# A change to a kernel

A Trainium2 kernel in Tile. Each change is traced through the code before it is run; then its result is given, and at the end why.

## The inputs

From the reference program:

~~~python
D_MODEL = 1024
BATCH = 1
SEQ = 128
DEPTH = 2
DEC_BATCH = 1
DEC_SEQ = 1024
PAST_LEN = 256
GRID_W = 64
GROUP_W = D_MODEL // 4
HEAD_DIM = 64
MLA_HEADS = GROUP_W // HEAD_DIM
MLA_NOPE = 64
MLA_ROPE = 32
MLA_VDIM = HEAD_DIM
MLA_KV_RANK = 128
MLA_QK = MLA_NOPE + MLA_ROPE
SWA_HEADS = GROUP_W // HEAD_DIM
SWA_KV_HEADS = 2
SWA_HD = HEAD_DIM
SWA_WINDOW = 128
SWA_BLOCK = 128
GDN_HEADS = GROUP_W // HEAD_DIM
GDN_DK = HEAD_DIM
GDN_DV = HEAD_DIM
GDN_CONV = 3
GDN_CHUNK = 64
HY_WIDTH = GROUP_W
HY_ORDER = 2
HY_CONV = 3
HY_BANDS = 8
HY_EMB = 1 + 2 * HY_BANDS
HY_FF = 64
D_FF = 4 * D_MODEL
Q_BLOCK = 128
ROPE_BASE = 10000.0
EPS = 1e-6
F32 = jnp.float32
IN_SIZES = (MLA_HEADS * MLA_QK, MLA_KV_RANK, MLA_ROPE,
            SWA_HEADS * SWA_HD, SWA_KV_HEADS * SWA_HD, SWA_KV_HEADS * SWA_HD,
            GDN_HEADS * (2 * GDN_DK + GDN_DV), GDN_HEADS * GDN_DV, 2 * GDN_HEADS, 2 * GDN_HEADS,
            (HY_ORDER + 1) * HY_WIDTH)
IN_COLS = sum(IN_SIZES)
~~~

The reference program's inputs, by name, type and shape:

~~~text
x_prompt: float32 [1, 128, 1024]
x_sample: float32 [1, 1024, 1024]
cache_mla_ckv: float32 [1, 2, 256, 128]
cache_mla_kpe: float32 [1, 2, 256, 32]
cache_swa_k: float32 [1, 2, 256, 2, 64]
cache_swa_v: float32 [1, 2, 256, 2, 64]
state_gdn: float32 [1, 2, 2, 4, 64, 64]
c: float32 [1, 1024]
c_ctx: float32 [1024]
w_ada: float32 [2, 1024, 6144]
b_ada: float32 [2, 6144]
g_pre_mix: float32 [2, 1024]
g_post_mix: float32 [2, 1024]
g_pre_mlp: float32 [2, 1024]
g_post_mlp: float32 [2, 1024]
w_in: float32 [2, 1024, 2864]
w_out: float32 [2, 1024, 1024]
mla_kv_norm: float32 [2, 128]
mla_w_ukv: float32 [2, 128, 512]
swa_sink: float32 [2, 4]
gdn_conv: float32 [2, 3, 768]
gdn_a_log: float32 [2, 2, 4]
gdn_dt_bias: float32 [2, 2, 4]
gdn_norm: float32 [2, 64]
hy_conv: float32 [2, 3, 768]
hy_w1: float32 [2, 17, 64]
hy_b1: float32 [2, 64]
hy_w2: float32 [2, 64, 64]
hy_b2: float32 [2, 64]
hy_w3: float32 [2, 64, 512]
hy_freq: float32 [2, 2, 64]
hy_decay: float32 [2, 512]
hy_bias: float32 [2, 2, 256]
mlp_w1: float32 [2, 1024, 4096]
mlp_w2: float32 [2, 4096, 1024]
~~~

## The kernel

This version passes the check below. Parts that the changes do not touch are left out, as marked.

~~~python
import contextlib
import itertools
import math
import numpy as np
import concourse.bass as bass
import concourse.bacc as bacc
import concourse.tile as tile
from concourse import mybir
from concourse.bass_utils import run_bass_kernel_spmd
F32 = mybir.dt.float32
F32R = mybir.dt.float32r
I32 = mybir.dt.int32
# ... lines 13 to 16 left out
D = 1024
DEPTH = 2
T = 1152
# ... lines 20 to 22 left out
NCH = ((0, 384), (384, 384), (768, 384))
def shape_constants():
# ... lines 25 to 28 left out
    same = (i[:, None] // 64) == (i[None, :] // 64)
# ... lines 30 to 43 left out
    def rope_rows(dim):
        co, si = angles(dim)
        C = np.repeat(co, 2, 1).T
        S = np.repeat(si, 2, 1).T * np.where(np.arange(dim) % 2 == 0, -1.0, 1.0)[:, None]
# ... lines 48 to 52 left out
    C = np.repeat(co, 2, 1)
    S = np.repeat(si, 2, 1) * np.where(np.arange(32) % 2 == 0, -1.0, 1.0)[None, :]
# ... lines 55 to 67 left out
    for k1 in range(7):
# ... lines 69 to 82 left out
def cols_in(w_in):
# ... lines 84 to 91 left out
    A = [o["gqkv"][k * 128:(k + 1) * 128] for k in range(6)]
# ... lines 93 to 95 left out
    B = np.concatenate([o["ga"], o["gb"], o["kpe"]])
    wa = w_in[:, :, np.concatenate(A)].reshape(DEPTH, 8, 128, 22, 128).transpose(0, 3, 2, 1, 4)
    wb = w_in[:, :, B].reshape(DEPTH, 8, 128, 48).transpose(0, 2, 1, 3)
# ... lines 99 to 136 left out
class Trunk:
    def __init__(self, tc, I, O, dbg=None, stop=None):
        self.tc, self.nc, self.I, self.O = tc, tc.nc, I, O
# ... lines 140 to 146 left out
    def W(self, shape=(T,), dt=F32, name="w", tag=None):
        tag = tag or self.small
        return self.pw[tag].tile([128] + list(shape), dt, tag=tag, name=self.nm(name))
    def H(self, shape=(512,), dt=F32, name="h", tag="H"):
        return self.pw[tag].tile([128] + list(shape), dt, tag=tag, name=self.nm(name))
    def P(self, shape=(512,), name="ps", tag="P"):
        return self.pp[tag].tile([128] + list(shape), F32, tag=tag, name=self.nm(name))
    def S(self, shape, name, bufs=2, dt=F32, p=128):
        return self.psm.tile([p] + list(shape), dt, tag=name, name=self.nm(name), bufs=bufs)
    def C(self, shape, name, src=None):
# ... lines 157 to 167 left out
    def mm3(self, out, l, r, start, stop):
        m = self.mm
        m(out, l[0], r[0], start, False)
        m(out, l[0], r[1], False, False)
        m(out, l[1], r[0], False, stop)
    def tr(self, out, in_):
        p = in_.shape[0]
        self.nc.tensor.transpose(out, in_, self.ident[:p, :p])
# ... lines 176 to 178 left out
    def load_rows(self, src, name, tag):
        hi = self.W((1024,), F32R, name + "h", tag[0])
        lo = self.W((1024,), F32R, name + "l", tag[1])
# ... lines 182 to 187 left out
    def load_cols(self, src, name):
        parts = []
        for q in range(2):
            st = self.H((4, 128), name=name, tag="T")
            self.nc.sync.dma_start(out=st, in_=src[:, 4 * q:4 * q + 4])
            hi = self.H((4, 128), F32R, name + "h", "L")
            self.nc.scalar.copy(out=hi, in_=st)
            parts.append((hi, self.lo_of(self.H((4, 128), F32R, name + "l", "L"), st, hi)))
        return lambda k: [x[:, k % 4] for x in parts[k // 4]]
# ... lines 197 to 200 left out
    def rsqrt_small(self, out, ss, scale, eps=EPS):
# ... lines 202 to 224 left out
        M, hi = 1.5 * 2 ** 23, 0.693359375
# ... lines 226 to 239 left out
                tc.tile_pool(name="small", bufs=1) as self.psm, \
# ... lines 241 to 249 left out
    def consts(self):
        I, nc = self.I, self.nc
# ... lines 252 to 271 left out
        for i in range(2):
            st = self.H(name="krs")
            nc.vector.memset(st, 1.0 - i)
            for a, n in ((0, 512), (512, 512), (1024, 384)):
                kr = self.H(dt=F32R, name="kr")
                nc.scalar.copy(out=kr[0:4, :n], in_=st[0:4, :n])
                nc.sync.dma_start(out=self.krow[i:i + 1, a:a + n], in_=kr[0:1, :n].bitcast(F32))
                for l in range(DEPTH):
# ... lines 280 to 283 left out
        self.gscr = self.dram((DEPTH, 6, 128, T), "gscr")
        self.uscr = self.dram((DEPTH, 3, 9, 128, 256), "uscr")
        self.zscr = self.dram((DEPTH, 2, 128, T), "zscr")
        self.oscr = self.dram((DEPTH, 8, 128, T), "oscr")
        self.hscr = self.dram((DEPTH, 2, 7, 128, 512), "hscr")
        self.hpscr = self.dram((DEPTH, 97, 2, 512), "hpscr")
        self.mod = [self.C((3, 8, 2, 2), f"mod{l}") for l in range(DEPTH)]
        self.gvec = {}
        for n in ("g_pre_mix", "g_post_mix", "g_pre_mlp", "g_post_mlp"):
            for l in range(DEPTH):
                self.gvec[n, l] = self.C((8,), f"{n}{l}", I[n][l])
        self.bada = [self.C((48,), f"bada{l}", I["b_ada"][l]) for l in range(DEPTH)]
        self.grow = self.dram((DEPTH, 2, 2, 8, 128), "grow")
        self.AB = [self.C((2, 8, 2), f"ab{l}") for l in range(DEPTH)]
    def ada(self, l, g):
        nc = self.nc
        ps = self.P(name="ada")
        for kt in range(8):
            for h in range(4):
                w = self.H(name="wada", tag="T")
                nc.sync.dma_start(out=w, in_=self.I["w_ada"][l, kt, :, g * 2048 + h * 512:g * 2048 + (h + 1) * 512])
                self.mm(ps[32 * h:32 * h + 32, :], self.cst[:, kt], w, kt == 0, kt == 7)
            yield
        row = self.H(name="adarow")
        nc.scalar.copy(out=row, in_=ps)
        pt = self.P((4, 2, 2, 32), name="adat")
        for b in range(4):
            self.tr(pt[:, b], row[:, b * 128:(b + 1) * 128])
        for half in range(2):
            o = self.mod[l][:, g, half * 4:half * 4 + 4]
            b = self.bada[l].rearrange("p (g s h b) -> p g s h b", g=3, s=2, h=2)[:, g, :, half].rearrange("p s b -> p b s")
            nc.vector.tensor_tensor(out=o, in0=pt[:, :, :, half, 0:2], in1=bc(b, 2), op=ALU.add)
        yield
    def sec(self, l, s):
        return self.mod[l][:, s // 2, :, s % 2]
    def pre_scale(self, l, which):
        A = self.AB[l][:, which]
        sc = self.sec(l, 1 + 3 * which)
        g = self.gvec["g_pre_mix" if which == 0 else "g_pre_mlp", l]
        self.nc.vector.scalar_tensor_tensor(out=A, in0=sc, scalar=1.0, in1=bc(g, 2), op0=ALU.add, op1=ALU.mult)
        return A, self.sec(l, 3 * which)
    def gate_rows(self, l, which):
        nc = self.nc
        g = self.gvec["g_post_mix" if which == 0 else "g_post_mlp", l]
        gc = self.S((2, 8), "gc", 1)
        nc.vector.tensor_tensor(out=gc.rearrange("p c k -> p k c"), in0=self.sec(l, 2 + 3 * which), in1=bc(g, 2), op=ALU.mult)
        pt = self.P((128,), "gr")
        self.tr(pt[:16], gc.rearrange("p c k -> p (c k)"))
        r = self.S((128,), "rowS", 1)
        nc.scalar.copy(out=r[:16], in_=pt[:16])
        nc.sync.dma_start(out=self.grow[l, which].rearrange("c k d -> (c k) d"), in_=r[:16])
    def gate_tile(self, l, which, cond, tag):
        src = self.grow[l, which, cond].rearrange("k d -> (k d)").unsqueeze(0).broadcast_to([128, 1024])
        t = [self.H(name="gate", tag=tag) if tag in "TLH" else None for _ in range(2)]
# ... lines 338 to 343 left out
    def rstd_of(self, halves, name):
        nc = self.nc
        j = self.S((512,), "sqj", 1, BF16)
        ss = self.S((2,), name + "ss", 4)
        for n in range(2):
            nc.scalar.activation(out=j, in_=halves[n], func=AF.Square, accum_out=ss[:, n:n + 1])
        r = self.S((1,), name + "r", 4)
# ... lines 351 to 382 stand in the diff
            nc.vector.scalar_tensor_tensor(out=y[:, a + 1:b], in0=x[:, a:b - 1], scalar=w[:, 0:1], in1=y[:, a + 1:b],
                                           op0=ALU.mult, op1=ALU.add)
            nc.vector.scalar_tensor_tensor(out=y[:, a:b - 1], in0=x[:, a + 1:b], scalar=w[:, 2:3], in1=y[:, a:b - 1],
                                           op0=ALU.mult, op1=ALU.add)
    def proj_tile(self, l, j, hi, lo, sink):
        w = self.load_cols(self.I["wa"][l, j], "wa")
        for a, n in NCH:
            ps = self.P(name="pj")
            for k in range(8):
                self.mm3(ps[:, :n], w(k), [hi[k][:, a:a + n], lo[k][:, a:a + n]], k == 0, k == 7)
            sink(ps[:, :n], slice(a, a + n))
    def proj_raw(self, l, j, hi, lo, name):
        o = self.W(name=name)
        self.proj_tile(l, j, hi, lo, lambda ps, s: self.nc.scalar.copy(out=o[:, s], in_=ps))
        return o
    def proj_conv(self, l, j, hi, lo, cw, name):
        nc = self.nc
        x = self.proj_raw(l, j, hi, lo, name + "x")
# ... lines 401 to 404 left out
    def split_ps(self, ps, hi, lo):
        self.nc.scalar.copy(out=hi, in_=ps)
        self.nc.vector.tensor_tensor(out=lo, in0=ps, in1=hi.bitcast(F32), op=ALU.subtract)
    def rope_rows(self, x, tab):
        nc = self.nc
        C = self.W((1024,), name="rC")
        nc.sync.dma_start(out=C, in_=self.I[tab][0])
        S = self.W((1024,), name="rS")
# ... lines 413 to 416 left out
        nc.vector.tensor_tensor(out=x[:, :1024], in0=x[:, :1024], in1=C, op=ALU.mult)
        nc.vector.tensor_tensor(out=x[:, :1024], in0=x[:, :1024], in1=sh, op=ALU.add)
    def mla_keys(self, l, gab, ckv):
        nc, I = self.nc, self.I
# ... lines 421 to 432 left out
        nc.sync.dma_start(out=self.O["n_kpe"][0, l], in_=gab[:, 8, 16:48])
# ... lines 434 to 437 left out
        V.tensor_copy(out=kp[:, 10], in_=gab[:, 8, 16:48])
# ... lines 439 to 442 left out
        x = gab[:, 0:8, 16:48]
# ... lines 444 to 451 left out
        for i, n in enumerate(("w_uk", "w_uv")):
            st = self.H((256,), name=n)
            nc.sync.dma_start(out=st, in_=I[n][l])
            nc.scalar.copy(out=ws[:, i, 0], in_=st)
            self.lo_of(ws[:, i, 1], st, ws[:, i, 0])
        wk, wv = ([ws[:, i, j] for j in range(2)] for i in range(2))
        for m0, mn in ((0, 4), (4, 4), (8, 3)):
            n = mn * 128
            cols = slice(m0 * 128, m0 * 128 + n)
            pt = self.P((4, 128), "ct")
            for j in range(mn):
                m = m0 + j
                self.tr(pt[:, j], ckv[:, m] if m < 8 else cc[:, m - 8] if m < 10 else ckv[:, 8])
            c = [self.H((4, 128), F32R, "cT") for _ in range(2)]
            fl = lambda t: t.rearrange("p m t -> p (m t)")[:, :n]
            self.split_ps(fl(pt), fl(c[0]), fl(c[1]))
            pr = self.P((4, 128), "kpT")
            for j in range(mn):
                self.tr(pr[:32, j], kp[:, m0 + j])
            r = [self.H(dt=F32R, name="kr") for _ in range(2)]
# ... lines 472 to 475 left out
            for hp in range(2):
                ps = self.P(name="k")
                self.mm3(ps[:, :n], [w[:, 128 * hp:128 * hp + 128] for w in wk], [fl(x) for x in c], True, True)
                k = [self.H(dt=F32R, name="kk") for _ in range(2)]
# ... lines 480 to 483 left out
            for j in range(mn):
                ps = self.P((4, 64), "v")
                self.mm3(ps, [x[:, j] for x in c], wv, True, True)
# ... lines 487 to 490 left out
    def swa_values(self, l, svT):
        nc, I = self.nc, self.I
        def put(x, m0, mn):
            x = x.rearrange("p m (g d) -> p m g d", g=2)
            for g in range(2):
                v = self.H((4, 128), F32R, "sV")[:, :mn]
                nc.scalar.copy(out=v[:, :, 0:64], in_=x[:, :, g])
                nc.vector.tensor_tensor(out=v[:, :, 64:128], in0=x[:, :, g], in1=v[:, :, 0:64].bitcast(F32), op=ALU.subtract)
                nc.sync.dma_start(out=self.svscr[l, g, m0:m0 + mn].rearrange("m p c -> p m c"), in_=v.bitcast(F32))
        for m0, mn in ((0, 4), (4, 4), (8, 1)):
            pt = self.P((4, 128), "svt")
            for j in range(mn):
                self.tr(pt[:, j], svT[:, (m0 + j) * 128:(m0 + j + 1) * 128])
            put(pt[:, :mn], m0 if m0 < 8 else 10, mn)
            if m0 == 8:
                t = self.H((128,), name="nv")
                nc.scalar.copy(out=t, in_=pt[:, 0])
# ... lines 508 to 513 left out
        pt = self.P((2, 128), "ckT")
        for j in range(2):
            self.tr(pt[:, j], cv[:, 1, j])
        k = self.H((2, 256), F32R, "sKC")
        self.split_ps(pt.rearrange("p m t -> p (m t)"), k[:, 0], k[:, 1])
        for i in range(2):
            for g in range(2):
                nc.sync.dma_start(out=self.skscr[l, g, i, :, 1024:1280], in_=k[64 * g:64 * g + 64, i].bitcast(F32))
# ... lines 522 to 528 stand in the diff
        self.lo_of(el[:, :n], e[:, :n], eh[:, :n])
        for v, (dst, cols) in zip(V, sub or [(po[:, :n], slice(0, n))]):
            self.mm(dst, v, eh[:, cols], first, False)
            self.mm(dst, v, el[:, cols], False, last)
        return e
    def add_sum(self, acc, e):
        self.nc.gpsimd.tensor_tensor(out=acc, in0=acc, in1=e, op=ALU.add)
    def finish(self, parts, outs):
        nc = self.nc
        psd = self.P((8,), name="den")
        k = len(parts)
        for i, (o, acc, es) in enumerate(parts):
            for b in range(4):
                q = slice(128 * b, 128 * b + 128)
                d = psd[:, 4 * i + b:4 * i + b + 1]
                self.mm(d, acc[:, q], self.ones[:, 0:1], True, es is None)
                if es is not None:
                    self.mm(d, es[0:1, q], self.ones[0:1, 0:1], False, True)
        r = self.S((8,), "rden", 2)
        nc.vector.reciprocal(out=r[:, :4 * k], in_=psd[:, :4 * k])
        pb = self.P(name="rb")
        for i in range(k):
            for b in range(4):
                self.mm(pb[64 * i:64 * i + 64, 128 * b:128 * b + 128], r[:, 4 * i + b:4 * i + b + 1].broadcast_to([128, 64]), self.ident)
        o = parts[0][0]
        nc.vector.tensor_tensor(out=o[:64 * k], in0=o[:64 * k], in1=pb[:64 * k], op=ALU.mult)
        for dst, i, cols in outs:
            nc.sync.dma_start(out=dst, in_=o[64 * i:64 * i + 64, cols])
    def fold(self, po, o, i):
        t = self.H(name="oh", tag="L")
        a, b = slice(64 * i, 64 * i + 64), slice(64 - 64 * i, 128 - 64 * i)
        self.nc.scalar.copy(out=t[a], in_=po[b])
        self.nc.vector.tensor_tensor(out=o[a], in0=po[a], in1=t[a], op=ALU.add)
    def row_out(self, l, j, cols, n, at=0, dt=F32R):
        nc = self.nc
        pt = self.P((128,), "mT")
        self.tr(pt[:n], cols)
        r = self.S((128,), "rowS" if at else "mrow", 1, dt)
        nc.scalar.copy(out=r[:n], in_=pt[:n])
# ... lines 568 to 572 left out
    def mla_prep(self, l, h):
        nc = self.nc
        Q = [self.W(dt=F32R, name="Q", tag=self.big) for _ in range(2)]
        K = [self.W(dt=F32R, name="K", tag=self.big) for _ in range(2)]
        V = self.W((9, 128), F32R, name="VA", tag=self.big)
        E = self.H((3, 128), F32R, name="E")
        nc.sync.dma_start(out=Q[0][:96].bitcast(F32), in_=self.qscr[l, h, 0, 0:96])
# ... lines 580 to 582 left out
        nc.sync.dma_start(out=Q[1][:97].bitcast(F32), in_=self.qscr[l, h, 1])
        nc.sync.dma_start(out=V.bitcast(F32), in_=self.vascr[l, h, 0:9].rearrange("m p c -> p m c"))
        nc.sync.dma_start(out=E[:, 2].bitcast(F32), in_=self.vascr[l, h, 9])
        self.job = (Q, K, V, E)
        mx = self.S((8, 3), "mx", 2)
        yield
        for t in range(8):
            q = Q[0][:96, t * 128:t * 128 + 128]
# ... lines 591 to 601 left out
        nc.sync.dma_start(out=Q[0][96:97, 0:1024].bitcast(F32), in_=self.mscr[l, h:h + 1, 0:1024])
        yield
    def mla_main(self, l, h, job):
        Q, K, V, E = job
        o = self.H(name="o")
        parts = []
        for b in range(2):
            q = [x[:97, 512 * b:512 * b + 512] for x in Q]
            po = self.P(name="O")
            acc = None
            for m in range(10):
                k = [x[:97, m * 128:m * 128 + 128] if m < 9 else E[:97, i] for i, x in enumerate(K)]
                ps = self.P(name="ST")
                self.mm3(ps, k, q, True, True)
                e = self.weigh(ps, 512, 96 ** -0.5, [V[:, m] if m < 9 else E[:, 2]], po, m == 0, m == 9, acc)
                if acc is None:
                    acc = e
                else:
                    self.add_sum(acc, e)
                yield
            self.fold(po, o, b)
            parts.append((o, acc, None))
        oT = self.oscr[l, h // 2, 64 * (h % 2):64 * (h % 2) + 64]
        self.finish(parts, [(oT[:, 512 * b:512 * b + 512], b, slice(0, 512)) for b in range(2)])
        yield
    def mla_prompt(self, l):
        nc = self.nc
        s = slice(1024, T)
        Q, K = (self.W((2, 4, 128), F32R, name=n, tag=self.big) for n in "QK")
        Q, K = ([x[:, i] for i in range(2)] for x in (Q, K))
        V = self.H((4, 128), F32R, name="V")
        for i in range(2):
            nc.sync.dma_start(out=K[i][:97].bitcast(F32), in_=self.kscr[l, :, i, :, 1280:1408].rearrange("h r c -> r h c"))
            p = 96 + i
            nc.sync.dma_start(out=Q[i][:p].bitcast(F32), in_=self.qscr[l, :, i, 0:p, s].rearrange("h r c -> r h c"))
        nc.sync.dma_start(out=V.bitcast(F32), in_=self.vascr[l, :, 10].rearrange("h p c -> p h c"))
        ps = self.P((4, 128), name="S")
        for h in range(4):
            self.mm(ps[:, h], Q[0][:96, h], K[0][:96, h])
# ... lines 641 to 643 left out
        nc.sync.dma_start(out=Q[0][96:97].rearrange("p h c -> p (h c)").bitcast(F32), in_=self.mscr[l, 4:5, 0:512])
        yield
        ps = self.P((4, 128), name="ST")
        for h in range(4):
            self.mm3(ps[:, h], [x[:97, h] for x in K], [x[:97, h] for x in Q], True, True)
        po = self.P((4, 128), name="O")
        e = self.weigh(ps.rearrange("p h c -> p (h c)"), 512, 96 ** -0.5, [V[:, h] for h in range(4)], None, True, True, None,
                       [(po[:, h], slice(128 * h, 128 * h + 128)) for h in range(4)])
        o = self.H(name="o")
        self.fold(po.rearrange("p h c -> p (h c)"), o, 0)
        self.finish([(o, e, None)], [(self.oscr[l, h // 2, 64 * (h % 2):64 * (h % 2) + 64, s], 0, slice(128 * h, 128 * h + 128))
# ... lines 655 to 662 left out
    def swa_shift(self, l, j, mx, sk):
# ... lines 664 to 669 left out
        for i in range(nh):
            nc.scalar.activation(out=es[:, i], in_=mr[:, i].bitcast(F32), func=AF.Exp, scale=0.125, bias=sk[:, 0, i:i + 1])
        self.row_out(l, j, mr.rearrange("p i t -> p (i t)").bitcast(F32), nh * n)
        self.row_out(l, j, es.rearrange("p i t -> p (i t)"), nh * n, 2048, F32)
    def swa_mask(self):
# ... lines 675 to 678 left out
        nc.scalar.copy(out=pm, in_=st)
        return pm
    def swa_prep(self, l, g, sk, pm):
        nc, I = self.nc, self.I
        V = nc.vector
        K, K1 = (self.W(dt=F32R, name=n, tag=self.big) for n in ("sK", "sK1"))
        Q = [self.W((2, 512), F32R, name="sQ", tag=self.big) for _ in range(2)]
        QL = [self.W((2, 512), F32R, name="sQL", tag=self.big) for _ in range(2)]
        VA = self.W((9, 128), F32R, name="sVA")
        E = self.H((3, 128), F32R, name="sE")
        src = self.skscr[l, g]
        for i in range(2):
            nc.sync.dma_start(out=K[64 * i:64 * i + 64].bitcast(F32), in_=src[i, :, 0:T])
            nc.sync.dma_start(out=E[64 * i:64 * i + 64, 0].bitcast(F32), in_=src[i, :, T:1280])
            for b in range(2):
                nc.sync.dma_start(out=Q[b][64 * i:64 * i + 64].bitcast(F32),
# ... lines 695 to 702 left out
        nc.sync.dma_start(out=VA.bitcast(F32), in_=self.svscr[l, g, 0:9].rearrange("m p c -> p m c"))
        nc.sync.dma_start(out=E[:, 2].bitcast(F32), in_=self.svscr[l, g, 9])
        smask = pm[:, 1:4].rearrange("p k c -> p (k c)").bitcast(F32)
        self.job = (K, K1, Q, QL, VA, E, pm)
        mx = self.S((2, 2, 8), "smx", 2)
        yield
        for t in range(8):
# ... lines 710 to 713 left out
            for i in range(2):
                q = Q[t // 4][:64, i, (t % 4) * 128:(t % 4) * 128 + 128]
# ... lines 716 to 719 left out
                V.tensor_tensor_reduce(out=ps[:, :n], in0=ps[:, :n], in1=smask[:, o0:o0 + n], scale=1.0,
# ... lines 721 to 729 left out
    def swa_main(self, l, g, job):
        nc, I = self.nc, self.I
        K, K1, Q, QL, VA, E, pm = job
        for B2 in range(2):
            parts = []
            o = self.H(name="o")
            for B in (2 * B2, 2 * B2 + 1):
                c0 = (B % 2) * 256
                es = self.H((2, 256), name="es")
                nc.sync.dma_start(out=es[0:1], in_=self.mscr[l, 5 + g, 2048:4096].rearrange("(o i t) -> o i t", o=1, i=2)[:, :, 256 * B:256 * B + 256])
                po = self.P((2, 256), name="sO")
                accv = None
                keys = [(2 * B, 0, 256), (2 * B + 1, 0, 256), (8, 0, 256), (9, 0, 256), (2 * B - 1, 0, 128), (2 * B + 2, 128, 128)]
                keys = [x for x in keys if 0 <= x[0] and (x[0] < 8 or x[1] == 0)]
                for ki, (m, q0, n) in enumerate(keys):
                    a, b = (x[:, m * 128:m * 128 + 128] if m < 9 else E[:, i] for i, x in enumerate((K, K1)))
                    qs = slice(c0 + q0, c0 + q0 + n)
                    ps = self.P(name="sT")
                    pv = ps[:, :2 * n].rearrange("p (i c) -> p i c", i=2)
                    masks = [(t, 3 if 2 * B + t > m else 1) for t in range(q0 // 128, (q0 + n) // 128) if m < 8 and 2 * B + t != m]
                    self.mm(pv, a, Q[B2][:, :, qs], True, False)
# ... lines 751 to 754 left out
                    v = VA[:, m] if m < 9 else E[:, 2]
                    e = self.weigh(ps, 2 * n, 0.125, [v], None, ki == 0, ki == len(keys) - 1, None,
                                   [(po[:, :, q0:q0 + n], slice(0, 2 * n))])
                    if accv is None:
                        acc, accv = e, e.rearrange("p (i c) -> p i c", i=2)
# ... lines 760 to 762 left out
                self.fold(po.rearrange("p i c -> p (i c)"), o, B % 2)
# ... lines 764 to 768 left out
    def swa_prompt(self, l, sk):
        nc, I = self.nc, self.I
        s = slice(1024, T)
        KV = self.W((6, 128), F32R, name="spK", tag=self.big)
        K, V = KV[:, 0:4], KV[:, 4:6]
        Q2 = self.W((2, 4, 128), F32R, name="spQ", tag=self.big)
        Q, QL = Q2[:, 0], Q2[:, 1]
# ... lines 776 to 785 left out
        ps = self.P((4, 128), name="sS")
# ... lines 787 to 795 left out
        ps = self.P((4, 128), name="sT")
# ... lines 797 to 822 left out
        nc, I = self.nc, self.I
# ... lines 824 to 833 left out
        be = self.S((9, 8), "gbe", 1)
# ... lines 835 to 855 left out
    def to_tok(self, src, dst=None, sq=None, tag="Q"):
        nc = self.nc
        for m0, mn in ((0, 4), (4, 4), (8, 1)):
            pt = self.P((4, 128), "tt", tag)
# ... lines 860 to 865 left out
    def gdn_pair(self, l, p, g, be, tag):
        self.scratch = "gs", 36
        nc, I = self.nc, self.I
        V = nc.vector
        W = lambda name, shape=(9, 2, 64): self.W(shape, name=name, tag=tag)
        small = lambda n: self.S((9, 2, 2), n, 2)
# ... lines 872 to 893 left out
        gc = small("gcp")
# ... lines 895 to 902 left out
        rows = rowt.rearrange("p k d m h -> p k m d h")
# ... lines 904 to 911 left out
        nc.scalar.copy(out=rs[:108], in_=pr[:108])
# ... lines 913 to 939 left out
        for dr in range(2):
# ... lines 941 to 943 left out
            R = []
# ... lines 945 to 1118 left out
        for m0, mn in groups:
            pt = self.P((4, 128), "oT", "Q")
            for j in range(mn):
                self.tr(pt[:, j], fl(o)[:, m0 + j])
            c = slice(m0 * 128, (m0 + mn) * 128)
            V.scalar_tensor_tensor(out=gz[:, c], in0=pt[:, :mn].rearrange("p m t -> p (m t)"), scalar=gn, in1=gz[:, c],
# ... lines 1125 to 1128 left out
    def dft_mats(self, name, tag):
        out = []
        for q in range(3):
            t = self.W((8, 128), name=name, tag=tag)
            self.nc.sync.dma_start(out=t, in_=self.I[name][:, 8 * q:8 * q + 8])
            out.append(t)
        return lambda b: out[b // 8][:, b % 8]
    def dft12(self, S0, S1, tag):
        V = self.nc.vector
        A = lambda n: self.W((4, 256), name=n, tag=tag)
        pm, sd, qt, ZA, ZB, ZC, ew = A("pm"), A("sd"), A("qt"), A("ZA"), A("ZB"), A("ZC"), A("ew")
        p, m, s, d = pm[:, 0:2], pm[:, 2:4], sd[:, 0:2], sd[:, 2:4]
        tt = lambda o, a, b, op: V.tensor_tensor(out=o, in0=a, in1=b, op=op)
# ... lines 1142 to 1171 left out
    def dft128(self, mats, k1, re, im, tag="P"):
        ps = self.P((2, 256), "X", tag)
        b = self.FB[k1]
        for o in range(2):
            self.mm(ps[:, o], mats(b + o), re, True, im is None)
# ... lines 1177 to 1183 stand in the diff
        w3, fp, w2, w1 = (small[:, a:b] for a, b in ((0, 512), (512, 706), (706, 770), (770, 834)))
        fp = fp.rearrange("p (c f) -> p c f", c=2)
        pp = self.S((4,), "hpp", 1)
        h = self.W(name="feats", tag=big)
        nd = self.S((9,), "ndist", 1)
        dec = self.H(name="dec")
        for dst, src in ((w1[:17], I["hy_w1"][l]), (w2[:64], I["hy_w2"][l]), (pp[:64], I["hy_pp"][l]), (h[:17], I["feats"]),
                         (nd, I["ndist"]), (w3[:64], I["hy_w3"][l]), (fp, I["fwdp"]), (dec, I["hy_decay"][l].broadcast_to([128, 512]))):
            nc.sync.dma_start(out=dst, in_=src)
        nc.scalar.activation(out=dec, in_=dec, func=AF.Abs)
        p = slice(0, 64)
# ... lines 1195 to 1201 stand in the diff
            k = self.W(name="hyk", tag=big)[p]
            h = a
            a = a[p]
# ... lines 1205 to 1212 left out
        mats = self.dft_mats("fwd", big)
        hb = self.H(name="hbias")
        nc.sync.dma_start(out=hb[0:1], in_=I["hy_bias"][l])
        hp = self.H(name="hp")
        for o in range(2):
# ... lines 1218 to 1224 stand in the diff
                if t1 == 8:
                    V.tensor_tensor(out=hp[:, q], in0=ps, in1=e, op=ALU.mult)
                else:
                    V.tensor_tensor(out=S[t1 // 4][:, t1 % 4], in0=ps, in1=e, op=ALU.mult)
            V.tensor_tensor(out=S[1][0:1, 0], in0=S[1][0:1, 0], in1=hb[0:1, q], op=ALU.add)
            yield
# ... lines 1231 to 1237 stand in the diff
            yield
        b = self.H(name="hbp")
# ... lines 1240 to 1246 stand in the diff
            nc.sync.dma_start(out=self.hpscr[l, :, c], in_=e[:97])
        yield
    def long_conv(self, l, o, S):
        nc = self.nc
        V = nc.vector
        fwd = self.dft_mats("fwd", self.big)
        Z = self.dft12(S[0], S[1], self.big)
        yield
        Y = {}
        for i, k1 in enumerate((0, 6, 3, 1, 5, 2, 4)):
            H = self.H((2, 256), name="Hs")
            nc.sync.dma_start(out=H.rearrange("p c n -> p (c n)"), in_=self.hscr[l, o, k1])
            X = self.dft128(fwd, k1, *Z[k1])
# ... lines 1260 to 1263 left out
            if i % 2 == 0:
                yt = self.W((4, 256), name="Y", tag=self.big)
# ... lines 1266 to 1268 left out
            Y[k1] = y
        yield
        inv = self.dft_mats("inv", self.big)
        def back(k1):
            ps = self.P((2, 256), name="iz")
            b = self.FB[k1]
            for o in range(2):
                self.mm(ps[:, o], inv(b + 2 * o), Y[k1][:, 0], True, False)
                self.mm(ps[:, o], inv(b + 2 * o + 1), Y[k1][:, 1], False, True)
# ... lines 1278 to 1280 left out
        tt = lambda o, a, b, op: V.tensor_tensor(out=o, in0=a, in1=b, op=op)
        st = lambda o, a, k, b, op=ALU.add: V.scalar_tensor_tensor(out=o, in0=a, scalar=k, in1=b, op0=ALU.mult, op1=op)
        A = lambda n: self.W((4, 256), name=n, tag=self.small if n in ("f1", "f2", "f3") else self.big)
        ps = self.P((2, 256), name="iz")
        for q, k1 in enumerate((0, 6)):
            b = self.FB[k1]
            self.mm(ps[:, q], inv(b), Y[k1][:, 0], True, False)
            self.mm(ps[:, q], inv(b + 1), Y[k1][:, 1], False, True)
        e0 = A("e0")
        nc.scalar.copy(out=e0[:, 0], in_=ps[:, 1])
# ... lines 1291 to 1294 left out
        for ka, kb in ((1, 5), (2, 4)):
            pb = back(kb)
            sbt = self.H((2, 256), name="sbt")
            nc.scalar.copy(out=sbt, in_=pb)
            pa = back(ka)
            t = A("pmx")
            tt(t[:, 0:2], pa, sbt, ad)
            tt(t[:, 2:4], pa, sbt, sb)
            pm.append(t)
        (A1, B1o, A1o, B1), (A2, B2o, A2o, B2) = ([t[:, i] for i in range(4)] for t in pm)
        z3 = back(3)
        y0, y1, f1, f2 = A("y0"), A("y1"), A("f1"), A("f2")
# ... lines 1307 to 1339 left out
    def prompt_conv(self, l, o, v, hp, fwdp, invp):
        nc = self.nc
        V = nc.vector
        ps = self.P((2, 256), name="pX")
        for c in range(2):
            self.mm(ps[:97, c], fwdp[:, c], v)
        t = self.W((4, 256), name="pt")
        H = hp[:97, :, 256 * o:256 * o + 256]
# ... lines 1348 to 1357 left out
    def hyena(self, l, oT):
# ... lines 1359 to 1364 left out
        for o in range(2):
            yield from self.long_conv(l, o, cur)
# ... lines 1367 to 1374 left out
        for g in range(3):
            t = self.H((256,), name="up")
            nc.sync.dma_start(out=t, in_=self.uscr[l, g, 8])
            up.append(t)
# ... lines 1379 to 1389 left out
        for c in range(2):
            q = slice(128 * c, 128 * c + 128)
            for m0, src in ((0, cur[0]), (4, cur[1]), (8, z.unsqueeze(1))):
                mn = 4 if m0 < 8 else 1
                pt = self.P((4, 128), name="hoT")
                for j in range(mn):
                    self.tr(pt[:, j], src[:, j, q])
                oT(6 + c, pt[:, :mn].rearrange("p m t -> p (m t)"), slice(m0 * 128, (m0 + mn) * 128))
            yield
    def hy_tok(self, l, j, y):
        q = slice(128 * (j % 2), 128 * (j % 2) + 128)
        for m0, mn in ((0, 4), (4, 4), (8, 1)):
            pt = self.P((4, 128), name="ht2")
            for i in range(mn):
                self.tr(pt[:, i], y[:, (m0 + i) * 128:(m0 + i + 1) * 128])
            t = self.H((4, 128), name="hu")
            self.nc.scalar.copy(out=t[:, :mn], in_=pt[:, :mn])
            self.nc.sync.dma_start(out=self.uscr[l, j // 2, m0:m0 + mn, :, q].rearrange("m p c -> p m c"), in_=t[:, :mn])
    def out_proj(self, l, tags):
        nc = self.nc
        Wo = [self.load_rows(self.I["w_out"][l, k * 128:(k + 1) * 128], "wo", tags[2 * k:2 * k + 2]) for k in range(8)]
        def f(ts):
            ops, out = [], []
            for t in ts:
                o = self.W((8, 128), name="o")
                nc.sync.dma_start(out=o, in_=self.oscr[l, :, :, t * 128:t * 128 + 128].rearrange("k p t -> p k t"))
                oh = self.W((8, 128), F32R, name="oh")
# ... lines 1417 to 1427 stand in the diff
        r = self.rstd_of(halves, "post")
        for n in range(2):
# ... lines 1430 to 1432 left out
    def load_x(self, t, src, tag):
        if tag == "L":
            x = [self.H(name="x", tag="L") for _ in range(2)]
            for n in range(2):
                self.nc.sync.dma_start(out=x[n], in_=src[t * 128:(t + 1) * 128, 512 * n:512 * n + 512])
            return x
        x = self.W((1024,), name="x", tag=tag)
        self.nc.sync.dma_start(out=x, in_=src[t * 128:(t + 1) * 128])
        return [x[:, 0:512], x[:, 512:1024]]
    def store_x(self, dst, x):
        for n in range(2):
            self.nc.sync.dma_start(out=dst[:, 512 * n:512 * n + 512], in_=x[n])
    def mlp(self, l, hi, lo):
# ... lines 1446 to 1459 stand in the diff
                    r = self.H(name="relu")
                    nc.scalar.activation(out=r[:, :n], in_=ps[:, :n], func=AF.Relu)
# ... lines 1462 to 1468 stand in the diff
                    ns = slice(512 * n, 512 * n + 512)
                    ps = self.P(name="mo")
                    for j in range(2):
                        self.mm3(ps, [x[:, ts] for x in us[j]], [x[:, ns] for x in w2s[j]], j == 0, j == 1)
                    if b == 0:
# ... lines 1474 to 1494 stand in the diff
        self.nc.scalar.copy(out=h, in_=x)
        return h, self.lo_of(self.W(dt=F32R, name="pl"), x, h)
    def proj_gdn(self, l, hi, lo):
        nc, I = self.nc, self.I
        gcw = self.S((6, 3), "gcw", 2)
        nc.sync.dma_start(out=gcw, in_=I["g_conv"][l])
        for j in (2, 4, 0, 3, 5, 1):
            y = self.proj_conv(l, j, hi, lo, gcw[:, j], "gc")
            nc.scalar.activation(out=y, in_=y, func=AF.Silu)
            nc.sync.dma_start(out=self.gscr[l, j], in_=y)
        for q in range(2):
            z = self.W(name="gz")
            self.proj_tile(l, 20 + q, hi, lo, lambda ps, s: nc.scalar.activation(out=z[:, s], in_=ps, func=AF.Silu))
            nc.sync.dma_start(out=self.zscr[l, q], in_=z)
    def proj_rest(self, l, hi, lo, gab):
        nc, I = self.nc, self.I
        hcw = self.S((6, 3), "hcw", 2)
        nc.sync.dma_start(out=hcw, in_=I["h_conv"][l])
        x = self.proj_raw(l, 19, hi, lo, "ckvT")
# ... lines 1514 to 1516 left out
        side = self.mla_keys(l, gab, ckv)
        for j in range(6):
            y = self.proj_conv(l, 6 + j, hi, lo, hcw[:, j], "hc")
            self.hy_tok(l, j, y)
            next(side, None)
            yield
        r = self.proj_raw(l, 12, hi, lo, "mr")
# ... lines 1524 to 1528 left out
        for j in range(2):
            t = [self.W(dt=F32R, name="mn") for _ in range(2)]
            self.proj_tile(l, 13 + j, hi, lo, lambda ps, c: self.split_ps(ps, t[0][:, c], t[1][:, c]))
# ... lines 1532 to 1535 left out
        x = self.proj_raw(l, 18, hi, lo, "svT")
        yield from self.swa_values(l, x)
        for j in (2, 0, 1):
            x = self.proj_raw(l, 15 + j, hi, lo, "sw")
            if j == 2:
                pt = self.P((128,), "kout")
                self.tr(pt, x[:, 1024:1152])
                ko = self.H((128,), name="ko")
                nc.scalar.copy(out=ko, in_=pt)
                nc.sync.dma_start(out=self.O["n_k"][0, l].rearrange("t g d -> t (g d)"), in_=ko)
            self.rope_rows(x, "rope_b")
            for i, t in enumerate(self.split_parked(x)):
                for g in range(2):
                    r = slice(64 * g, 64 * g + 64)
# ... lines 1550 to 1555 left out
    def sink(self, l):
        def f(kt, ps, s):
            w = s.stop - s.start
            t = self.H(name="osk")
            self.nc.scalar.copy(out=t[:, :w], in_=ps)
            self.nc.sync.dma_start(out=self.oscr[l, kt, :, s], in_=t[:, :w])
        return f
    def run(self, *gens):
        for _ in weave(gens):
            pass
    def layer(self, l):
        I, nc = self.I, self.nc
        R = [["A"] * 12 + ["C"] * 4, ["B"] * 12 + ["D"] * 4]
        if l % 2:
            R.reverse()
        self.big, self.gdn_tag, self.spare = R[0][0], R[1][0], "C"
# ... lines 1572 to 1600 stand in the diff
                z = self.W(name="z")
                nc.sync.dma_start(out=z, in_=self.oscr[l, k])
                nc.sync.dma_start(out=self.O["oT"][k], in_=z)
        self.gate_rows(l, 0)
# ... lines 1605 to 1612 stand in the diff
                x = self.load_x(t, x0, self.big)
# ... lines 1614 to 1621 stand in the diff
            if c not in gate2:
                gate2[c] = self.gate_tile(l, 1, c, "H")
            x = self.load_x(t, self.xres, "L")
            self.post([acc[t][:, 0:512], acc[t][:, 512:1024]], x, gate2[c])
            if l + 1 < DEPTH:
# ... lines 1627 to 1631 left out
        if l + 1 == DEPTH:
            for t in range(9):
                tail(t)
def weave(gens):
    gens = [[g, n, 0.0] for g, n in gens]
    while gens:
        for e in list(gens):
            e[2] += e[1]
            while e[2] >= 1:
                e[2] -= 1
                try:
                    next(e[0])
# ... lines 1644 to 1649 left out
def kernel(**inputs):
# ... lines 1651 to 1653 left out
    I = {k: nc.dram_tensor("in_" + k, v.shape, mybir.dt.from_np(v.dtype), kind="ExternalInput").ap()
         for k, v in arrays.items()}
# ... lines 1656 to 1659 left out
    return tuple(np.asarray(r.results[0]["out_" + k]) for k, _ in OUTS)
~~~

## The check

Each version is built for the chip and then run in the instruction-level simulator with its race detector on. The run must end, and the outputs must be finite and agree with the reference within bounds. A version can fail by a data race, a semaphore race, a deadlock, NaN or inf, wrong values, a read of memory that it has not written, or a refusal by the build. The simulator fills memory that was never written with NaN and refuses most reads of bytes that still belong to an earlier tile. Tile gives a tile its slot at its first write; tiles of one tag take their slots in the order in which the code first writes them, while other ready work may be reordered; a deadlock over slots is found when the kernel is built.

## Change 1, to the kernel above

~~~diff
--- before.py
+++ after.py
@@ -351,32 +351,30 @@
         nc.vector.tensor_tensor(out=r, in0=ss[:, 0:1], in1=ss[:, 1:2], op=ALU.add)
         self.rsqrt_small(r, r, 1.0 / D)
         return r
-    def norm_transpose(self, xt, A, B, tags):
+    def norm_transpose(self, tags, A, B, psum="Q", tag="H"):
         nc = self.nc
         out = [self.W(dt=F32R, name="hT", tag=t) for t in tags]
         hi, lo = out[0::2], out[1::2]
-        for tg in ((0, 1, 2), (3, 4, 5), (6, 7, 8)):
-            xs = []
-            for t in tg:
-                x = xt(t)
-                r = self.rstd_of(x, "pre")
-                for n in range(2):
-                    nc.scalar.activation(out=x[n], in_=x[n], func=AF.Copy, scale=r)
-                xs.append(x)
-            o = tg[0] * 128
+        def rows(x):
+            r = self.rstd_of(x, "pre")
+            nc.scalar.activation(out=x[0], in_=x[0], func=AF.Copy, scale=r)
+            nc.vector.tensor_scalar(out=x[1], in0=x[1], scalar1=r, scalar2=None, op0=ALU.mult)
+        def group(g, xs):
+            o = 384 * g
             sl = slice(o, o + 384)
             for k in range(8):
-                pt = self.P(name="ht", tag="Q")
+                pt = self.P(name="ht", tag=psum)
                 for j in range(3):
                     self.tr(pt[:, j * 128:(j + 1) * 128], xs[j][k // 4][:, (k % 4) * 128:(k % 4) * 128 + 128])
-                h = self.H(name="h")
-                for c, a, b in ((0, 0, 384 if o < 768 else 256), (1, 256, 384)):
-                    if c == 0 or o == 768:
+                h = self.H(name="h", tag=tag)
+                for c, a, b in ((0, 0, 384 if g < 2 else 256), (1, 256, 384)):
+                    if c == 0 or g == 2:
                         nc.scalar.activation(out=h[:, a:b], in_=pt[:, a:b], func=AF.Identity,
                                              bias=B[:, k, c:c + 1], scale=A[:, k, c:c + 1])
                 nc.vector.tensor_copy(out=hi[k][:, sl], in_=h[:, :384])
                 self.lo_of(lo[k][:, sl], h[:, :384], hi[k][:, sl])
-        return hi, lo
+                yield
+        return hi, lo, rows, group
     def conv3(self, y, x, w, dst0=None):
         nc = self.nc
         for a, b in ((0, 1024), (1024, 1152)):
@@ -522,7 +520,7 @@
         yield
     def weigh(self, ps, n, scale, V, po, first, last, acc, sub=None):
         nc = self.nc
-        e = self.H(name="e", tag="L")
+        e = self.W((512,), name="e")
         nc.scalar.activation(out=e[:, :n], in_=ps[:, :n], func=AF.Exp, scale=scale)
         eh, el = self.H(dt=F32R, name="eh", tag="L"), self.H(dt=F32R, name="el", tag="L")
         nc.scalar.copy(out=eh[:, :n], in_=e[:, :n])
@@ -1177,7 +1175,7 @@
             if im is not None:
                 self.mm(ps[:, o], mats(b + 2 + o), im, False, True)
         return ps
-    def hy_filters(self, l, big):
+    def hy_filters(self, l, big, psum):
         nc, I = self.nc, self.I
         V = nc.vector
         small = self.W(name="hyw")
@@ -1195,7 +1193,7 @@
         for st, w in ((0, w1[:17]), (1, w2[p])):
             a = self.W(name="hya", tag=big)
             for c0, n in NCH:
-                ps = self.P(name="hy")
+                ps = self.P(name="hy", tag=psum)
                 self.mm(ps[p, :n], w, h[:w.shape[0], c0:c0 + n])
                 V.tensor_scalar(out=a[p, c0:c0 + n], in0=ps[p, :n], scalar1=pp[p, 2 * st:2 * st + 1],
                                 scalar2=pp[p, 2 * st + 1:2 * st + 2], op0=ALU.add, op1=ALU.mult)
@@ -1218,7 +1216,7 @@
             q = slice(256 * o, 256 * o + 256)
             S = [self.W((4, 256), name="hS", tag=big) for _ in range(2)]
             for t1 in range(9):
-                ps = self.P((256,), name="hf")
+                ps = self.P((256,), name="hf", tag=psum)
                 self.mm(ps, h[p, t1 * 128:(t1 + 1) * 128], w3[p, q])
                 e = self.H((256,), name="he")
                 nc.scalar.activation(out=e, in_=dec[:, q], func=AF.Exp, scale=nd[:, t1:t1 + 1])
@@ -1231,7 +1229,7 @@
             Z = self.dft12(S[0], S[1], big)
             yield
             for k1 in range(7):
-                ps = self.dft128(mats, k1, *Z[k1])
+                ps = self.dft128(mats, k1, *Z[k1], psum)
                 e = self.H(name="hE")
                 nc.scalar.copy(out=e, in_=ps.rearrange("p c n -> p (c n)"))
                 nc.sync.dma_start(out=self.hscr[l, o, k1], in_=e)
@@ -1240,7 +1238,7 @@
         nc.sync.dma_start(out=b[64:65], in_=I["hy_bias"][l])
         V.tensor_tensor(out=hp[64:65], in0=hp[64:65], in1=b[64:65], op=ALU.add)
         for c in range(2):
-            ps = self.P(name="hP")
+            ps = self.P(name="hP", tag=psum)
             self.mm(ps[:97], fp[:, c], hp)
             e = self.H(name="hE")
             nc.scalar.copy(out=e[:97], in_=ps[:97])
@@ -1417,11 +1415,12 @@
                 nc.scalar.copy(out=oh, in_=o)
                 ops.append((oh, self.lo_of(self.W((8, 128), F32R, name="ol"), o, oh)))
                 out.append([self.P(name="op", tag="PQ"[i]) for i in range(2)])
+            yield out
             for k in range(8):
                 for O, ps in zip(ops, out):
                     for n in range(2):
                         self.mm3(ps[n], [x[:, k] for x in O], [x[:, 512 * n:512 * n + 512] for x in Wo[k]], k == 0, k == 7)
-            return out
+                yield
         return f
     def post(self, halves, x, gate):
         nc = self.nc
@@ -1446,14 +1445,14 @@
         nc = self.nc
         acc = [self.W((1024,), name="acc", tag=self.big) for _ in range(9)]
         for b in range(16):
-            us, w2s = [], []
+            us, w1s, w2s = [], [], []
             for j in (2 * b, 2 * b + 1):
-                w1 = self.load_cols(self.I["w1"][l, j], "w1")
+                w1s.append(self.load_cols(self.I["w1"][l, j], "w1"))
                 w2s.append(self.load_rows(self.I["w2"][l, j * 128:(j + 1) * 128], "w2", [self.small] * 2))
-                uh = self.W(dt=F32R, name="uh", tag=self.big)
-                ul = self.W(dt=F32R, name="ul", tag="C" if j % 2 else self.big)
-                for c0, n in NCH:
-                    s = slice(c0, c0 + n)
+                us.append((self.W(dt=F32R, name="uh", tag=self.big), self.W(dt=F32R, name="ul", tag="C" if j % 2 else self.big)))
+            for c0, n in NCH:
+                s = slice(c0, c0 + n)
+                for w1, (uh, ul) in zip(w1s, us):
                     ps = self.P(name="hid", tag="Q")
                     for k in range(8):
                         self.mm3(ps[:, :n], w1(k), [hi[k][:, s], lo[k][:, s]], k == 0, k == 7)
@@ -1462,7 +1461,6 @@
                     nc.vector.scalar_tensor_tensor(out=r[:, :n], in0=ps[:, :n], scalar=0.0, in1=r[:, :n], op0=ALU.max, op1=ALU.mult)
                     nc.scalar.copy(out=uh[:, s], in_=r[:, :n])
                     self.lo_of(ul[:, s], r[:, :n], uh[:, s])
-                us.append((uh, ul))
             for t in range(9):
                 ts = slice(t * 128, t * 128 + 128)
                 for n in range(2):
@@ -1474,21 +1472,25 @@
                         nc.vector.tensor_copy(out=acc[t][:, ns], in_=ps)
                     else:
                         nc.vector.tensor_tensor(out=acc[t][:, ns], in0=acc[t][:, ns], in1=ps, op=ALU.add)
-        return acc
+            yield acc
     def proj_gab(self, l, hi, lo):
         nc = self.nc
-        gab = self.S((9, 48), "gab", 1)
         st = self.H((8, 48), name="wb", tag="T")
         nc.sync.dma_start(out=st, in_=self.I["wb"][l])
-        w = [self.H((8, 48), F32R, name="wb") for _ in range(2)]
+        w = [self.H((8, 48), F32R, name="wb", tag="L") for _ in range(2)]
         nc.scalar.copy(out=w[0], in_=st)
         self.lo_of(w[1], st, w[0])
+        x = self.W(name="gabT")
+        for a, n in NCH:
+            ps = self.P(name="pj")
+            for k in range(8):
+                self.mm3(ps[:48, :n], [y[:, k] for y in w], [hi[k][:, a:a + n], lo[k][:, a:a + n]], k == 0, k == 7)
+            nc.scalar.copy(out=x[:48, a:a + n], in_=ps[:48, :n])
+        gab = self.S((9, 48), "gab", 1)
+        pt = self.P((9, 48), name="gabt")
         for t in range(9):
-            ts = slice(t * 128, t * 128 + 128)
-            ps = self.P((48,), name="pt")
-            for k in range(8):
-                self.mm3(ps, [hi[k][:, ts], lo[k][:, ts]], [x[:, k] for x in w], k == 0, k == 7)
-            nc.scalar.copy(out=gab[:, t], in_=ps)
+            self.tr(pt[:, t], x[:48, t * 128:t * 128 + 128])
+        nc.scalar.copy(out=gab, in_=pt)
         return gab
     def split_parked(self, x):
         h = self.W(dt=F32R, name="ph")
@@ -1572,29 +1574,36 @@
         self.small = R[1][-1]
         x0 = I["x"] if l == 0 else self.xres
         if l == 0:
-            fil = self.hy_filters(0, R[1][0])
+            fil = self.hy_filters(0, R[1][0], "Q")
             next(fil)
             self.run((self.ada(l, 0), 1))
             self.run((fil, 1))
         prev = getattr(self, "tail", None)
-        hi, lo = self.norm_transpose(prev or (lambda t: self.load_x(t, x0, self.small)), *self.pre_scale(l, 0), R[0])
+        hi, lo, rows, group = self.norm_transpose(R[0], *self.pre_scale(l, 0), *(("P", "L") if l == 0 else ("Q", "H")))
+        xt = prev or (lambda t: self.load_x(t, x0, self.small))
+        for q in range(3):
+            xs = [xt(t) for t in range(3 * q, 3 * q + 3)]
+            for x in xs:
+                rows(x)
+            self.run((group(q, xs), 1))
         gab = self.proj_gab(l, hi, lo)
         g, be = self.gdn_shared(l, gab)
         self.proj_gdn(l, hi, lo)
         for p in range(2):
             self.gdn_pair(l, p, g, be, self.gdn_tag)
-        self.run((self.proj_rest(l, hi, lo, gab), 1))
+        def adas():
+            if l == 0:
+                for a in ((0, 1), (0, 2)):
+                    yield from self.ada(*a)
+        side = adas()
+        self.run((self.proj_rest(l, hi, lo, gab), 1), (side, 0.5))
         self.small = R[0][-1]
         def rest():
             yield from self.hyena(l, self.sink(l))
             yield from self.attention(l)
             if l + 1 < DEPTH:
-                yield from self.hy_filters(l + 1, self.big)
-        def adas():
-            if l == 0:
-                for a in ((0, 1), (0, 2), (1, 0), (1, 1), (1, 2)):
-                    yield from self.ada(*a)
-        self.run((rest(), 1), (adas(), 0.4))
+                yield from self.hy_filters(l + 1, self.big, "P")
+        self.run((rest(), 1), (side, 0.4))
         op = self.out_proj(l, R[1])
         if "oT" in self.dbg and l == self.dbg.get("l", 1):
             for k in range(8):
@@ -1605,8 +1614,8 @@
         self.gate_rows(l, 1)
         gate, xs = {}, []
         A, B = self.pre_scale(l, 1)
-        for ts in ([0], [1], [2], [3], [4], [5], [6], [7, 8]):
-            for t, ps in zip(ts, op(ts)):
+        def finish(ts, out):
+            for t, ps in zip(ts, out):
                 c = 0 if t < 8 else 1
                 if c not in gate:
                     gate[c] = self.gate_tile(l, 0, c, self.big)
@@ -1614,8 +1623,25 @@
                 self.post(ps, x, gate[c])
                 self.store_x(self.xres[t * 128:(t + 1) * 128], x)
                 xs.append(x)
-        hi, lo = self.norm_transpose(lambda t: xs[t], A, B, R[1])
-        acc = self.mlp(l, hi, lo)
+        for ts in range(7):
+            g = op([ts])
+            out = next(g)
+            self.run((g, 1))
+            finish([ts], out)
+        hi, lo, rows, group = self.norm_transpose(R[1], A, B)
+        for x in xs[:6]:
+            rows(x)
+        g = op([7, 8])
+        out = next(g)
+        self.run((g, 1), (group(0, xs[0:3]), 1), (group(1, xs[3:6]), 1))
+        finish([7, 8], out)
+        for x in xs[6:]:
+            rows(x)
+        self.run((group(2, xs[6:]), 1))
+        g = self.mlp(l, hi, lo)
+        acc = next(g)
+        nxt = itertools.chain(*(self.ada(l + 1, a) for a in range(3))) if l + 1 < DEPTH else iter(())
+        self.run((g, 1), (nxt, 2))
         gate2 = {}
         def tail(t):
             c = 0 if t < 8 else 1
~~~

### Trace

1. Hunks in order.
 - `norm_transpose`: takes `tags` first, returns `hi, lo, rows, group`. Half 1 is scaled on VectorE. `group` is a generator with selectable PSUM tag and staging tag.
 - `weigh`: `e` moves from tag L to `self.W((512,))`, that is tag `self.small`.
 - `hy_filters` and its `dft128` call: PSUM tag becomes a parameter.
 - `out_proj`: `f` becomes a generator, yielding `out`, then once per k.
 - `mlp`: both `w1` loads come first, the chunk loop is outside the j loop, `acc` is yielded per b.
 - `proj_gab`: product transposed to [48, tokens], then nine PE transposes into one bank.
 - `layer`: `adas` is split, `op([7, 8])` is woven with two norm groups, `ada(l + 1, …)` is woven with `mlp`.

2. Do the new `norm_transpose` arguments land correctly? The first call is `norm_transpose(R[0], *self.pre_scale(l, 0), *(("P", "L") if l == 0 else ("Q", "H")))`, giving tags, A, B, psum, tag. In `group`, g=0 covers 0:384, g=1 384:768, g=2 768:1152. At g=2 the pieces are 0:256 with c=0 and 256:384 with c=1, the same split as `o == 768`. Three groups of three tiles cover 9.

3. `rows`: is `tensor_scalar(out=x[1], in0=x[1], scalar1=r, scalar2=None, op0=ALU.mult)` legal? Operands are SBUF fp32 with a [128,1] scalar. The Trainium skill allows a [P,1] scalar on the vector engine. `rstd_of` reads both halves before either is scaled, and `r` has 4 slots and lives only within one `rows` call. The in-place write after `store_x` follows a DMA read of x, a tracked tile access. Nothing is left unordered.

4. `weigh`: `e` keeps length 512, so `e.rearrange("p (i c) -> p i c", i=2)` holds. Slots: in l=0 attention `self.small` is C. The old `out_proj` at [7, 8] kept oh7, ol7, o8, oh8, ol8 alive, so C has at least 5. `mla_main` holds acc0, acc1 and a running e: 3. `swa_main` holds VA, perhaps the next group's VA, two acc and e: 5. Does 5 close on itself? Each e is freed by `add_sum`, and acc is freed by `finish`, both issued ahead of the next request. The tag of `pm` and the bodies of `swa_shift` are left out, so a margin cannot be shown.

5. `hy_filters`: `dft128(self, mats, k1, re, im, tag="P")` needs both re and im, so `*Z[k1], psum` puts the tag last. Layer 0 uses Q, layer 1 uses P; each tile is at most one bank.

6. `proj_gab`: `mm3(ps[:48, :n], [y[:, k] for y in w], [hi[k]…, lo[k]…])`: stationary [128,48], moving [128,384], output 48 by 384, one bank. The three products hh, hl, lh are the same set as before. `x[:48, a:a+n]` is filled for 0, 384 and 768, hence all 1152 columns before `self.tr(pt[:, t], x[:48, …])`. The transpose takes `ident[:48, :48]` and writes [128,48]. `pt` is 9·48·4 = 1728 bytes, below 2048. These transposes only overwrite, so clearing the bank's bits harms nothing here. Rows 48 to 127 of `x` are never read.

7. `out_proj` woven: does `norm_transpose(R[1], …)` take slots that `Wo` still holds? `Wo[k]` uses `tags[2 * k:2 * k + 2]`; hi[k], lo[k] use the same two tags. Round 1: op k=0 makes the last read of `Wo[0]`, then group 0 first writes hi[0], lo[0], then group 1 writes columns 384:768. Round 4: op k=3 frees `Wo[3]`, then hi[3], lo[3]. Round 8 is the same with k=7. `out = next(g)` stops at `yield out` before any matmul, so op is never behind. Every release precedes its taker in PE order.

8. PSUM in that weave: `op([7, 8])` holds two P and two Q banks over all eight rounds; each `ht` needs a transient Q. This demands at least 3 Q slots. The pool sizes are left out. With Q=2 the third bank would never come. The older code needed two Q at [7, 8], so the printed lines neither prove nor refute 3.

9. x slots: `xs` holds 9 A tiles plus two gate tiles, as before; group 2 runs after `finish([7, 8], out)`. `rows` on xs[:6] precedes the transposes reading them, and xs[6:] are scaled before `group(2, xs[6:])`. Late binding: `finish` uses `xs` after `gate, xs = {}, []`, so the list is the fresh one.

10. `mlp`: `w1s` now keeps two `load_cols` alive. One has 2 hi and 2 lo in L, so two need 8 L slots until chunk 768 is done. With fewer, the second load would wait for matmuls behind its own use. Layer 1's `tail` path proves 6 (three x of two halves); the L count is left out. Eight is the natural double buffer for `load_cols`, but this is plausible rather than shown.

11. `mlp` other slots, l=0: A holds 9 acc plus uh0, ul0, uh1 = 12; C holds four w2 plus ul1 = 5. These totals equal the old ones. Order: chunk 0 writes uh0, ul0, uh1, ul1; b=1 takes them only after b=0's t loop, issued earlier. Each u column is written in all three chunks before `for t in range(9)`. The first `next(g)` runs b=0, which copies into acc; later b add. `yield acc` sits in the b loop, so `run` does b=1 to 15.

12. `ada` placement: (0,1) and (0,2) run in one weave with `proj_rest`; weave drains every generator, so the second use of `side` ends at once. Their results are read by `hyena`-later `gate_rows(l, 0)`, `gate_rows(l, 1)` and `pre_scale(l, 1)`. The `ada` bank stays open in P across many `mo` tiles in other banks, and its four matmuls use separate quadrants. T and H use is transient.

13. Weighing: no value, ordering or unwritten read fault appears. The open risks are slot counts: 8 in L for `w1s`, 3 in Q for the weave, and C in attention; any shortfall is a deadlock at build. The riskiest new access is hi[k] over `Wo[k]`, closed by `yield` after each k in `f`. A pass is forecast, with deadlock as the main alternative.

Verdict before the run: it passes the check (chance of passing: 73 in 100).

### Result

The version deadlocked.

~~~text
DeadlockException: Deadlock detected!
Tile gc_5487_27414 (needed by I-27415, InstTensorTensor from kernel.py::329) is waiting for a slot of tag 'gc' of pool 'small' (bufs=1); all of that tag's slots are held by gc_5484_27407.
Tile w1_5703_28433 (needed by I-28434, InstDMACopy from kernel.py::192) is waiting for a slot of tag 'T' of pool 'poolT' (bufs=4); all of that tag's slots are held by w1_5691_28409, w1_5694_28415, w2_5699_28423, w2_5700_28427.
Tile K_5316_26839 (needed by I-26841, InstDMACopy from kernel.py::632) is waiting for a slot of tag 'B' of pool 'poolB' (bufs=12); all of that tag's slots are held by sK1_5039_25899, sK1_5168_26332, sK_5038_25898, sK_5167_26331, sQL_5042_25902, sQL_5043_25903, sQL_5171_26335, sQL_5172_26336, sQ_5040_25900, sQ_5041_25901, sQ_5169_26333, sQ_5170_26334.
Tile es_5235_26571 (needed by I-26572, InstDMACopy from kernel.py::737) is waiting for a slot of tag 'H' of pool 'poolH' (bufs=6); all of that tag's slots are held by es_5157_26303, es_5192_26408, o_5156_26302, pmask_5037_25896, sE_5045_25905, sE_5174_26338.
Tile e_5202_26439 (needed by I-26440, InstActivation from kernel.py::524) is waiting for a slot of tag 'D' of pool 'poolD' (bufs=4); all of that tag's slots are held by e_5160_26310, e_5195_26415, sVA_5044_25904, sVA_5173_26337.
Tile sT_5216_26484 (needed by I-26485, InstMatmult from kernel.py::167) is waiting for a slot of tag 'P' of pool 'poolpsP' (bufs=4); all of that tag's slots are held by sO_5193_26410, sT_5201_26435, sT_5205_26448, sT_5212_26472.
If the tiles on a line above must be live at the same time, raise bufs= for their tag or give some of them another tag.
  line 1683, in kernel: with tile.TileContext(nc, schedule_with_timeline_sim=True) as tc:
~~~

## Trying a fix

Tag D has bufs=4. Held are sVA_5044 and sVA_5173, the value tiles of two swa groups, and e_5160 and e_5195, the sums of the two B passes kept in `parts` for `finish`. e_5202, the next exponential, needs a fifth slot before `add_sum` can consume it, and e_5195 stays live until then. The change brought this about with `e = self.W((512,), name="e")`: in layer 1 `R.reverse()` makes `self.small = R[0][-1]` equal D. Step 4 counted five but weighed only layer 0, whose tag is C. The B, H, P, T and gc lines are work behind this stall. One repair is to take the exponentials out of the four-slot tag. B is full and H has six held of six, so L, where they lived in the passing version, is the place.

~~~diff
--- before.py
+++ after.py
@@ -521,5 +521,5 @@
     def weigh(self, ps, n, scale, V, po, first, last, acc, sub=None):
         nc = self.nc
-        e = self.W((512,), name="e")
+        e = self.H(name="e", tag="L")
         nc.scalar.activation(out=e[:, :n], in_=ps[:, :n], func=AF.Exp, scale=scale)
         eh, el = self.H(dt=F32R, name="eh", tag="L"), self.H(dt=F32R, name="el", tag="L")
~~~

D then holds only the two sVA tiles here, and attention draws on L exactly as in the passing version, whose pool size is untouched. The message stands in layer 1, so layer 0's weave and paired `w1` loads already obtained their slots in Q and L. What remains hidden is layer 1's `op([7, 8])` in the four-slot D, where `ol` of tile 8 relies on tile 7's matmuls going ahead, as before, and any race or value fault. A pass is likely. Chance of passing: 82 in 100.

The patched version passed the check.

The run confirms that moving `e` back to L clears the D stall, that L copes with it and that no second fault follows; the patched version was not run on a chip. It cures the fault and gives up one part of the change, the exponentials outside L. The cause's "stays live until then" says too little of e_5195: as the sum of its B pass it lives on until `finish`.

## Why change 1 failed

The rule that decides is Tile's: a tile keeps its slot until its last reader, and a request beyond the tag's slots waits. The two sums are last read in `finish`, after the loop over both B, and that point cannot be reached while a key's exponential has no slot. Before the change the exponentials and sums lived in L, which left D in this phase to the two value tiles.

On a chip. The build stops while the instructions are being ordered, so no program exists and nothing reaches a chip.

The trace in hindsight. Step 4 went wrong. It counted the demand correctly ("VA, perhaps the next group's VA, two acc and e: 5") but set it against "C has at least 5", which is layer 0's tag. For `e`, layer 1 was never traced, although `["B"] * 12 + ["D"] * 4` lists four tiles of D.

The bound was weakly argued too: it came from the order of `out_proj`'s writes, although ready matmuls may be reordered and release `oh`, `ol` early. The kernel before the change made the same writes in layer 1, where the tag is the four-slot D, and passed, so those writes do not prove five slots.

"acc is freed by `finish`, both issued ahead of the next request" is false: B=0's `acc` outlives every request of B=1.

The doubts over L (step 10) and Q (step 8) were not the fault; the patched version keeps those lines and builds. Step 13 named tag C in attention among the risks, the right place under the wrong layer's tag.

To carry over. When a change moves a short-lived tile into a tag chosen by a variable such as `self.small`, count its live tiles, prefetched ones included, against that tag's slots in every layer the variable can name. A tile read by a closing step after a loop stays live through all later trips of that loop, unless that read is ready earlier and is reordered ahead of them.
